# A change to a kernel

A Trainium2 kernel in Tile. Each change is traced through the code before it is run; then its result is given, and at the end why.

## The inputs

From the reference program:

~~~python
D_MODEL = 1024
BATCH = 1
SEQ = 1024
DEPTH = 1
N_MIXERS = 2
N_ATTN_LAYERS = (DEPTH + N_MIXERS - 1) // N_MIXERS
N_FOURIER_LAYERS = DEPTH // N_MIXERS
N_DIFF_HEADS = 8
DIFF_HEAD_DIM = D_MODEL // N_DIFF_HEADS // 2
DIFF_V_DIM = 2 * DIFF_HEAD_DIM
Q_BLOCK = 128
N_FOURIER_GROUPS = 4
FOURIER_GROUP_DIM = D_MODEL // N_FOURIER_GROUPS
N_EXPERT_GROUPS = 4
EXPERTS_PER_GROUP = 4
N_EXPERTS = N_EXPERT_GROUPS * EXPERTS_PER_GROUP
EXPERT_TOP_K = 2
D_EXPERT = D_MODEL // 2
N_ADA = 6
ADA_INIT_SCALE = 0.5
EPS = 1e-6
kernel_name = "hybrid_diffattn_fnet_hmoe_adaln"
_drawn_inputs = setup_inputs
def setup_inputs(seed: int = 0) -> dict:
    key = jax.random.key(seed)
    ks = jax.random.split(key, 24)
    D = D_MODEL
    def nrm(k, shape, scale):
        return jax.random.normal(k, shape, jnp.float32) * scale
    return {
        "x": nrm(ks[0], (BATCH, SEQ, D), 1.0),
        "c": nrm(ks[1], (BATCH, D), 1.0),
        "ada_w": nrm(ks[2], (DEPTH, D, N_ADA * D), ADA_INIT_SCALE * D ** -0.5),
        "ada_b": nrm(ks[3], (DEPTH, N_ADA * D), 0.02),
        "norm_mix": 1.0 + nrm(ks[4], (DEPTH, D), 0.02),
        "norm_ffn": 1.0 + nrm(ks[5], (DEPTH, D), 0.02),
        "attn_w_in": nrm(ks[6], (N_ATTN_LAYERS, D, 3 * D), D ** -0.5),
        "attn_lam_q1": nrm(ks[7], (N_ATTN_LAYERS, DIFF_HEAD_DIM), 0.1),
        "attn_lam_k1": nrm(ks[8], (N_ATTN_LAYERS, DIFF_HEAD_DIM), 0.1),
        "attn_lam_q2": nrm(ks[9], (N_ATTN_LAYERS, DIFF_HEAD_DIM), 0.1),
        "attn_lam_k2": nrm(ks[10], (N_ATTN_LAYERS, DIFF_HEAD_DIM), 0.1),
        "attn_subln": 1.0 + nrm(ks[11], (N_ATTN_LAYERS, DIFF_V_DIM), 0.02),
        "attn_w_out": nrm(ks[12], (N_ATTN_LAYERS, N_DIFF_HEADS * DIFF_V_DIM, D), (N_DIFF_HEADS * DIFF_V_DIM) ** -0.5),
        "fourier_w_in": nrm(ks[13], (N_FOURIER_LAYERS, D, D), D ** -0.5),
        "fourier_w_out": nrm(ks[14], (N_FOURIER_LAYERS, D, D), D ** -0.5),
        "router_group_w": nrm(ks[15], (DEPTH, D, N_EXPERT_GROUPS), D ** -0.5),
        "router_group_b": nrm(ks[16], (DEPTH, N_EXPERT_GROUPS), 0.01),
        "router_expert_w": nrm(ks[17], (DEPTH, D, N_EXPERT_GROUPS, EXPERTS_PER_GROUP), D ** -0.5),
        "router_expert_b": nrm(ks[18], (DEPTH, N_EXPERT_GROUPS, EXPERTS_PER_GROUP), 0.01),
        "expert_w_gate": nrm(ks[19], (DEPTH, N_EXPERTS, D, D_EXPERT), D ** -0.5),
        "expert_w_up": nrm(ks[20], (DEPTH, N_EXPERTS, D, D_EXPERT), D ** -0.5),
        "expert_w_down": nrm(ks[21], (DEPTH, N_EXPERTS, D_EXPERT, D), D_EXPERT ** -0.5),
        "norm_final": 1.0 + nrm(ks[22], (D,), 0.02),
    }
def setup_inputs(seed=0):
    import zlib
    import numpy as np
    out = dict(_drawn_inputs(seed))
    spreads = {}
    factors = {'norm_mix': 8.0,
     'norm_ffn': 5.288,
     'attn_lam_q1': 41.56,
     'attn_lam_k1': 60.744,
     'attn_lam_q2': 8.0,
     'attn_lam_k2': 8.0,
     'attn_subln': 7.882,
     'router_group_b': 8.0,
     'router_expert_b': 8.0,
     'norm_final': 8.038}
    for name, (base, spread) in spreads.items():
        noise = np.random.default_rng([zlib.crc32(name.encode()), seed]).standard_normal(out[name].shape)
        drawn = base * np.exp(spread * noise) if base else spread * noise
        out[name] = __import__('jax').numpy.asarray(drawn.astype(out[name].dtype))
    for name, factor in factors.items():
        out[name] = (out[name] * factor).astype(out[name].dtype)
    return out
~~~

## The kernel

This version passes the check below. Parts that the changes do not touch are left out, as marked.

~~~python
import concourse.bass as bass
import concourse.tile as tile
from concourse import mybir
F32 = mybir.dt.float32
F32R = mybir.dt.float32r
BF = mybir.dt.bfloat16
F16 = mybir.dt.float16
I32 = mybir.dt.int32
AF = mybir.ActivationFunctionType
OP = mybir.AluOpType
AX = mybir.AxisListType
PSUM = bass.MemoryType.PSUM
DRAM = bass.MemoryType.DRAM
P = 128
S = 1024
D = 1024
KT = D // P
TB = S // P
H = 8
DH = 64
G = 4
E = 4
NE = G * E
F = 512
EPS = 1e-6
LAM_INIT = 0.2
PAD_ROWS = P
def f(ap):
    return ap.bitcast(F32)
def build(tc, x, c, ada_w, ada_b, norm_mix, norm_ffn, w_in, lq1, lk1, lq2, lk2, subln, w_out,
# ... lines 31 to 37 left out
    def bcast(row):
        return row.to_broadcast([P, row.shape[-1]])
    const = tc.alloc_tile_pool(name="const", bufs=1)
    dram = tc.alloc_tile_pool(name="dram", bufs=1, space=DRAM)
    od = dram.tile([H, P, S], F32, name="od")
    h2d = dram.tile([S + PAD_ROWS, D], F32, name="h2d")
    accd = dram.tile([S + PAD_ROWS, D], F32, name="accd")
    modd = dram.tile([4, D], F32, name="modd")
# ... lines 46 to 48 left out
    ident = const.tile([P, P], F32, name="ident")
    ones = const.tile([P, P], F32, name="ones")
    onesm = const.tile([P, P], F32, name="onesm")
    epst = const.tile([P, 1], F32, name="epst")
    cols = const.tile([P, 40], F32, name="cols")
    scol = const.tile([P, KT], F32, name="scol")
    shcol = const.tile([P, KT], F32, name="shcol")
    gcol = const.tile([P, 1], F32, name="gcol")
    nlam = const.tile([P, 1], F32, name="nlam")
    L = const.tile([P, TB, 20], F32, name="L")
    hpool = tc.alloc_tile_pool(name="hT", bufs=1)
    hH = hpool.tile([P, KT, S], F32R, name="hH", tag="hH")
    hL = hpool.tile([P, KT, S], F32R, name="hL", tag="hL")
    wpool = tc.alloc_tile_pool(name="w", bufs=2)
    WB = 2
    negd_pool = tc.alloc_tile_pool(name="negd", bufs=1)
    negd = negd_pool.tile([P, 1920], F16, name="negd")
    ps = tc.alloc_tile_pool(name="ps", bufs=1, space=PSUM)
    st = tc.alloc_tile_pool(name="start", bufs=1)
    def ps_s():
        return ps.tile([P, S], F32, name="S", bufs=2)
    def ps_mm():
        return ps.tile([P, 512], F32, name="mm", bufs=2)
    def ps_tp():
        return ps.tile([P, 4, P], F32, name="tp")
    def ps_av():
        return ps.tile([P, 512], F32, name="av")
    LD = 16
    def ld_tile():
        return st.tile([P, D], F32, name="ld", bufs=LD)
    crow = st.tile([8, P], F32, name="crow")
# ... lines 80 to 85 left out
    rows = st.tile([32, P], F32, name="rows")
# ... lines 87 to 89 left out
    NQ = 4
    QC = D // NQ
    KQ = KT // NQ
    adv = ada_w[:, 0:2 * D].rearrange("(k p) (j n) -> p k j n", p=P, j=2)
    aw = {}
    def load_aw(qt):
        for kh in range(0, KT, 2):
            a = ld_tile().rearrange("p (k j n) -> p k j n", k=2, j=2)
            for j in range(2):
                nc.sync.dma_start(a[:, :, j], adv[:, kh:kh + 2, j, qt * QC:(qt + 1) * QC])
            for i in range(2):
                aw[qt, kh + i] = a[:, i]
    Q, K, V = {}, {}, {}
    WS = {}
    def load_raw_w(h, m, raw=None):
        if raw is None:
            raw = wpool.tile([P, KT, P], F32, name="wraw", bufs=2)
        n0 = m * D + h * P
        nc.sync.dma_start(raw, w_in[:, :, n0:n0 + P])
        return raw
    def split_w(h, m, raw, pool=None, eng=nc.gpsimd):
        nb = 1 if pool else 2
        wh = (pool or wpool).tile([P, KT, P], F32R, name="wh", bufs=nb)
        wl = (pool or wpool).tile([P, KT, P], F32R, name="wl", bufs=nb)
        nc.scalar.copy(wh, raw)
        eng.tensor_tensor(wl, raw, f(wh), op=OP.subtract)
        WS[h, m] = (wh, wl)
    def load_split(h, m):
        split_w(h, m, load_raw_w(h, m))
# ... lines 119 to 121 left out
    idn = st.tile([P, P], F32, name="idn")
    nc.gpsimd.iota(idn, pattern=[[-1, P]], base=0, channel_multiplier=1, allow_small_or_imprecise_dtypes=True)
# ... lines 124 to 127 left out
    nc.gpsimd.iota(negd, pattern=[[-1, 1920]], base=896, channel_multiplier=1, allow_small_or_imprecise_dtypes=True)
    condc = const.tile([P, KT], F32, name="condc")
    cond = st.tile([P, KT], F32, name="cond")
# ... lines 131 to 134 left out
    xT = st.tile([P, KT, S], F32, name="xT")
    ss = st.tile([P, TB], F32, name="ss")
    rst = st.tile([P, TB], F32, name="rst")
    def square(t):
        nc.scalar.activation(ps_s(), xb[t], AF.Square, accum_out=ss[:, t:t + 1])
    def macc_step(qt, k):
        a = aw[qt, k]
        if k == 0:
            MA[qt] = st.tile([P, 2, QC], F32, name="macc", bufs=1)
            nc.vector.tensor_scalar(MA[qt], a, condc[:, 0:1], None, op0=OP.mult)
        else:
            nc.vector.scalar_tensor_tensor(MA[qt], a, condc[:, k:k + 1], MA[qt], op0=OP.mult, op1=OP.add)
    MA = {}
# ... lines 148 to 162 left out
        nc.scalar.activation(r, r, AF.Exp, scale=-0.5)
# ... lines 164 to 210 left out
    def chain_mm(pq, h, m, ch, k):
        wh, wl = WS[h, m]
        n = slice(ch * 512, (ch + 1) * 512)
        for i, (w, t) in enumerate(((wh, hH), (wh, hL), (wl, hH))):
            nc.tensor.matmul(pq, w[:, k], t[:, k, n], start=(k == 0 and i == 0), stop=(k == KT - 1 and i == 2))
            yield
    def quarter_chains(qt, ms, at=None):
        for k in range(qt * KQ, (qt + 1) * KQ):
            if at and k == qt * KQ + 1:
                at()
            for i in range(3):
                for m, ch in ms:
                    wh, wl = WS[0, m]
                    w, t = ((wh, hH), (wl, hH), (wh, hL))[i]
                    nc.tensor.matmul(chains[m, ch], w[:, k], t[:, k, ch * 512:(ch + 1) * 512],
                                     start=(k == 0 and i == 0), stop=(k == KT - 1 and i == 2))
# ... lines 227 to 229 left out
    for k in range(KT):
        macc_step(0, k)
    split_w(0, 2, wr[2], st, nc.vector)
    mod_quarter(0)
    for qt in range(NQ):
        if qt + 1 < NQ:
            quarter_chains(qt, order, lambda: mod_quarter(qt + 1))
        else:
            quarter_chains(qt, order[:3])
            quarter_chains(qt, order[3:])
    nc.vector.tensor_scalar(gcol, cols[:, 32:33], 1.0 - LAM_INIT, None, op0=OP.mult)
    lamv = st.tile([P, 4, DH], F32, name="lamv")
    for i, a in enumerate((lq1, lk1, lq2, lk2)):
        nc.sync.dma_start(lamv[:, i], bcast(a))
    lsum = st.tile([P, 2], F32, name="lsum")
    for i in range(2):
        lj = st.tile([P, DH], F32, name="lj")
        nc.vector.tensor_tensor(lj, lamv[:, 2 * i], lamv[:, 2 * i + 1], op=OP.mult)
        nc.vector.tensor_reduce(lsum[:, i:i + 1], lj, axis=AX.X, op=OP.add)
    nc.scalar.activation(lsum, lsum, AF.Exp)
    nc.vector.tensor_tensor(nlam, lsum[:, 1:2], lsum[:, 0:1], op=OP.subtract)
    nc.vector.tensor_scalar(nlam, nlam, LAM_INIT, None, op0=OP.subtract)
    zr = st.tile([P, 256], F32, name="zr")
    nc.gpsimd.memset(zr, 0.0)
    for i in range(4):
        nc.sync.dma_start(h2d[S:S + PAD_ROWS, i * 256:(i + 1) * 256], zr)
        nc.sync.dma_start(accd[S:S + PAD_ROWS, i * 256:(i + 1) * 256], zr)
    st.release()
    at = tc.alloc_tile_pool(name="attn", bufs=1, reuse_waits="tile")
    def evac_q(h, ch, pq):
        sc = DH ** -0.5 * 2.0 ** (h + 1)
        a = at.tile([P, 2, 512], F32R, name="Q", bufs=3)
        nc.scalar.activation(a[0:64, 0], pq[0:64], AF.Copy, scale=sc)
        nc.scalar.activation(a[64:128, 1], pq[64:128], AF.Copy, scale=sc)
        nc.vector.scalar_tensor_tensor(a[64:128, 0], pq[0:64], sc, f(a[0:64, 0]), op0=OP.mult, op1=OP.subtract)
        nc.vector.scalar_tensor_tensor(a[0:64, 1], pq[64:128], sc, f(a[64:128, 1]), op0=OP.mult, op1=OP.subtract)
        Q[h, ch] = a
    def evac_k(h, ch, pk):
        if ch == 0:
            K[h, 0] = at.tile([P, 3, S], F32R, name="K", bufs=2)
        b = K[h, ch] = K[h, 0]
        n = slice(ch * 512, (ch + 1) * 512)
        nc.scalar.copy(b[:, 0, n], pk)
        if h == 0:
            nc.scalar.copy(b[64:128, 1, n], pk[0:64])
            nc.scalar.copy(b[0:64, 2, n], pk[64:128])
        nc.vector.tensor_tensor(b[0:64, 1, n], pk[0:64], f(b[0:64, 0, n]), op=OP.subtract)
        nc.vector.tensor_tensor(b[64:128, 2, n], pk[64:128], f(b[64:128, 0, n]), op=OP.subtract)
        if h:
            nc.gpsimd.tensor_copy(b[64:128, 1, n], f(b[0:64, 0, n]))
            nc.gpsimd.tensor_copy(b[0:64, 2, n], f(b[64:128, 0, n]))
    def evac_v(h, ch, pv):
        vt = at.tile([P, 512], F32, name="vt")
        nc.scalar.copy(vt, pv)
        return vt
    def finish_v(h, ch, vt):
        pt = ps_mm()
        for i in range(4):
            nc.tensor.transpose(pt[:, i * P:(i + 1) * P], vt[:, i * P:(i + 1) * P], ident)
            yield
        v = at.tile([P, 2, 512], F32R, name="V", bufs=4)
        nc.scalar.copy(v[:, 0], pt)
        nc.vector.tensor_tensor(v[:, 1], pt, f(v[:, 0]), op=OP.subtract)
        V[h, ch] = v
    def mm_gen(h, m, ch):
        pq = ps_mm()
        for k in range(KT):
            yield from chain_mm(pq, h, m, ch, k)
        return pq
# ... lines 299 to 324 left out
    def fill(n):
        while n > 0 and fill_q and fill_q[0][0] <= now[0]:
            try:
                next(fill_q[0][1])
                n -= 1
            except StopIteration:
                fill_q.pop(0)
    def until(d, key):
        while key not in d:
            fill(1)
    def qk(h, qb):
# ... lines 336 to 342 left out
        es, rs = [], []
# ... lines 344 to 353 left out
        for m in range(2):
            e = at.tile([P, S], F32, name="E", bufs=4)
            mn = at.tile([P, 1], F32, name="mn", bufs=4)
# ... lines 357 to 359 left out
            sm = at.tile([P, 1], F32, name="sm", bufs=4)
            nc.scalar.activation(e, e, AF.Exp, bias=mn, scale=-1.0, accum_out=sm)
            r = at.tile([P, 1], F32, name="r", bufs=4)
# ... lines 363 to 365 left out
        r2 = at.tile([P, 1], F32, name="r2", bufs=4)
        nc.scalar.activation(es[0], es[0], AF.Copy, scale=rs[0])
        nc.vector.tensor_tensor(r2, rs[1], nlam, op=OP.mult)
        nc.vector.scalar_tensor_tensor(es[0], es[1], r2, es[0], op0=OP.mult, op1=OP.add)
        return es[0]
    AT = {}
    def tr(h, qb, a, kk):
        if qb % 2 == 0 and kk == 0:
            AT[h, qb // 2] = (at.tile([P, KT, 256], F32R, name="aH", bufs=2),
                              at.tile([P, KT, 256], F32R, name="aL", bufs=2))
# ... lines 376 to 381 left out
        with tc.high_priority(offset=60):
            nc.scalar.copy(th[:, kk * 4:kk * 4 + 4, q], pt)
            nc.vector.tensor_tensor(tl[:, kk * 4:kk * 4 + 4, q], pt, f(th[:, kk * 4:kk * 4 + 4, q]), op=OP.subtract)
    def av(h, qp):
# ... lines 386 to 396 left out
        sq = at.tile([P, 256], F32, name="sq", bufs=2)
        nc.scalar.activation(sq, o, AF.Square)
        return h, qp, po, sq
    def av_norm(h, qp, po, sq):
        o = po[:, 0:256]
        ms = po[:, 256:512]
        nc.tensor.matmul(ms, onesm, sq, start=True, stop=True)
        nc.scalar.activation(sq, ms, AF.Ln, bias=epst)
        nc.scalar.activation(sq, sq, AF.Exp, scale=-0.5)
        on = at.tile([P, 256], F32, name="on", bufs=2)
        nc.vector.scalar_tensor_tensor(on, o, gcol, sq, op0=OP.mult, op1=OP.mult)
        nc.sync.dma_start(od[h, :, qp * 256:(qp + 1) * 256], on)
    def mod_gen():
        for j in range(8):
            c0 = 2 * D + j * 512
            acc = at.tile([P, 512], F32, name="macc2")
            aws = []
            for k in range(KT):
                a = at.tile([P, 512], F32, name="aw2", bufs=2)
# ... lines 416 to 421 left out
            bb = at.tile([1, 512], F32, name="bb", tag="aw2", bufs=2)
# ... lines 423 to 427 left out
    A = {}
    q1 = ps_av()
    for k in range(KT):
        for _ in chain_mm(q1, 0, 0, 1, k):
# ... lines 432 to 439 left out
    for ch in range(2):
        for _ in finish_v(0, ch, v0[ch]):
            pass
    evac_q(0, 1, q1)
    start_order.__exit__(None, None, None)
    tc.no_sync_barrier()
    def post_consts():
        cst = at.tile([P, 3, D], F32, name="K", bufs=2)
        g1b, sh2b, s2b = (cst[:, i] for i in range(3))
        nfb = at.tile([P, D], F32, name="V", bufs=4)
        nc.sync.dma_start(g1b, bcast(modd[0:1]))
        nc.sync.dma_start(sh2b, bcast(modd[1:2]))
        nc.sync.dma_start(s2b, bcast(modd[2:3]))
        nc.sync.dma_start(nfb, bcast(norm_ffn))
        nc.vector.scalar_tensor_tensor(s2b, s2b, 1.0, nfb, op0=OP.add, op1=OP.mult)
        return g1b, sh2b, s2b
    def router_bias():
        srow = at.tile([8, P], F32, name="srow", tag="on", bufs=2)
        nc.sync.dma_start(srow, modd[1:2].rearrange("b (k p) -> (b k) p", p=P))
        pt = ps_tp().rearrange("p a b -> p (a b)")
        nc.tensor.transpose(pt[:, 0:8], srow, ident[0:8, 0:8])
        shc = at.tile([P, KT], F32, name="shc", tag="sq", bufs=2)
        nc.vector.tensor_copy(shc, pt[:, 0:8])
        sw = at.tile([P, KT, 20], F32, name="sw", tag="on", bufs=2)
        nc.vector.tensor_tensor(sw, wr20, shc[:, :, None].to_broadcast([P, KT, 20]), op=OP.mult)
        pb = ps_tp().rearrange("p a b -> p (a b)")[:, 0:20]
        for k in range(KT):
            nc.tensor.matmul(pb, ones, sw[:, k], start=(k == 0), stop=(k == KT - 1))
        nc.vector.tensor_tensor(br20, br20, pb, op=OP.add)
    WO = []
    def load_wo(h):
        if not WO:
            WO.append(hpool.tile([P, H, D], F32R, name="woH", tag="hH"))
            WO.append(hpool.tile([P, H, D], F32R, name="woL", tag="hL"))
        wr = wpool.tile([P, D], F32, name="wraw", bufs=2)
        nc.sync.dma_start(wr, w_out[:, h])
        nc.scalar.copy(WO[0][:, h], wr)
        nc.gpsimd.tensor_tensor(WO[1][:, h], wr, f(WO[0][:, h]), op=OP.subtract)
    def post_gen(cst):
        g1b, sh2b, s2b = cst
        st = {}
        def load(t):
            tk = slice(t * P, (t + 1) * P)
            orw = wpool.tile([P, H, P], F32, name="wraw", bufs=2)
            nc.sync.dma_start(orw, od.rearrange("h p t -> p h t")[:, :, tk])
            oH = wpool.tile([P, H, P], F32R, name="wh", bufs=2)
            oL = wpool.tile([P, H, P], F32R, name="wl", bufs=2)
            nc.scalar.copy(oH, orw)
            nc.vector.tensor_tensor(oL, orw, f(oH), op=OP.subtract)
            st[t] = [oH, oL]
        def chunk(t, n):
            oH, oL = st[t][:2]
            ns = slice(n * 512, (n + 1) * 512)
            py = ps_mm()
            for h in range(H):
                for s, (w, wt) in enumerate(((oH, WO[0]), (oH, WO[1]), (oL, WO[0]))):
                    nc.tensor.matmul(py, w[:, h], wt[:, h, ns], start=(h == 0 and s == 0), stop=(h == H - 1 and s == 2))
                    yield
            a, xt, sq, rst = st[t][2:6]
            nc.vector.tensor_tensor(a[:, ns], py, g1b[:, ns], op=OP.mult)
            nc.vector.tensor_tensor(xt[:, ns], xt[:, ns], a[:, ns], op=OP.add)
            nc.vector.tensor_tensor(a[:, ns], xt[:, ns], s2b[:, ns], op=OP.mult)
            nc.scalar.activation(py, xt[:, ns], AF.Square, accum_out=sq[:, n:n + 1])
            if n == 0:
                nc.scalar.activation(sq[:, 0:1], sq[:, 0:1], AF.Identity, scale=1.0 / D, bias=epst)
            else:
                nc.scalar.activation(rst, sq[:, 1:2], AF.Ln, scale=1.0 / D, bias=sq[:, 0:1])
                nc.scalar.activation(rst, rst, AF.Exp, scale=-0.5)
                nc.sync.dma_start(accd[t * P:(t + 1) * P], xt)
        def trans(t, kk, pt=None):
            a = st[t][2]
            if kk == 0:
                st[t].append(at.tile([P, KT, P], F32, name="Q", bufs=3))
            h2T = st[t][6]
            if pt is None:
                pt = ps_tp() if kk == 0 else ps_av().rearrange("p (a b) -> p a b", b=P)
            for i in range(4):
                k = kk * 4 + i
                nc.tensor.transpose(pt[:, i], a[:, k * P:(k + 1) * P], ident)
                yield
            nc.scalar.copy(h2T[:, kk * 4:kk * 4 + 4], pt)
        def write_h2(t):
            a, rst = st[t][2], st[t][5]
            nc.vector.scalar_tensor_tensor(a, a, rst, sh2b, op0=OP.mult, op1=OP.add)
            nc.sync.dma_start(h2d[t * P:(t + 1) * P], a)
        def router(t, ks, pl):
            h2T = st[t][6]
            for k in ks:
                nc.tensor.matmul(pl, h2T[:, k], wr20[:, k], start=(k == 0), stop=(k == KT - 1))
                yield
            if k == KT - 1:
                nc.vector.scalar_tensor_tensor(L[:, t], pl, st[t][5], br20, op0=OP.mult, op1=OP.add)
        def pl_tp():
            return ps_tp().rearrange("p a b -> p (a b)")[:, 0:20]
        load(0)
        for t in range(TB):
            if t + 1 < TB:
                while now[0] < 7 * 8 + 2 * ((t + 1) // 2) + 4 and now[0] < 64:
                    yield
                load(t + 1)
            tg, nb = ("V", 4) if t % 2 else ("Q", 3)
            xt = at.tile([P, D], F32, name="xt", tag="V", bufs=4)
            nc.sync.dma_start(xt, x[t * P:(t + 1) * P])
            st[t] += [at.tile([P, D], F32, name="hrow", tag=tg, bufs=nb), xt,
                      const.tile([P, 2], F32, name="s2", bufs=2), const.tile([P, 1], F32, name="r2", bufs=2)]
            yield from chunk(t, 0)
            if t == 0:
                router_bias()
            if t:
                yield from trans(t - 1, 0)
                yield from trans(t - 1, 1)
            if t < TB - 1:
                yield from chunk(t, 1)
                if t:
                    yield from router(t - 1, range(KT), pl_tp())
                    write_h2(t - 1)
        t = TB - 1
        last_order = tc.manual_schedule(engines={mybir.EngineType.Activation, mybir.EngineType.DVE})
        last_order.__enter__()
        write_h2(t - 1)
        c1 = chunk(t, 1)
        for _ in range(12):
            next(c1)
        yield from trans(t, 0, ps_s()[:, 0:512].rearrange("p (a b) -> p a b", b=P))
        yield from router(t - 1, range(KT), pl_tp())
        for _ in range(11):
            next(c1)
        pl = ps_s()[:, 0:20]
        yield from router(t, range(4), pl)
        for _ in c1:
            pass
        yield from trans(t, 1)
        yield from router(t, range(4, KT), pl)
        write_h2(t)
        last_order.__exit__(None, None, None)
    wr20 = const.tile([P, KT, 20], F32, name="wr20")
    nc.sync.dma_start(wr20[:, :, 0:4], rgw[0].rearrange("(k p) g -> p k g", p=P))
    nc.sync.dma_start(wr20[:, :, 4:20], rew[0].rearrange("(k p) g e -> p k (g e)", p=P))
    br20 = const.tile([P, 20], F32, name="br20")
    nc.sync.dma_start(br20[:, 0:4], bcast(rgb))
    nc.sync.dma_start(br20[:, 4:20], bcast(reb.rearrange("b g e -> b (g e)")))
    seq = [(h, qb) for h in range(H) for qb in range(8)]
    for h in range(1, H):
        fill_q.append(((h - 1) * 8 + (h > 1), gens.get(h) or qkv_gen(h)))
    mods = mod_gen()
    pend = None
    norm_pend = None
    for i, (h, qb) in enumerate(seq):
# ... lines 588 to 590 left out
        if h == H - 1 and qb in (2, 3):
            for j in range(4):
                load_wo((qb - 2) * 4 + j)
            if qb == 3:
                cst = post_consts()
                fill_q.append((7 * 8 + 4, post_gen(cst)))
        if i + 1 < len(seq):
            A[seq[i + 1]] = qk(*seq[i + 1])
# ... lines 599 to 610 left out
        if i >= 2:
            for _ in range(2 if i % 4 == 0 else 1):
                next(mods, None)
        if qb % 2 == 1:
            pend = (h, qb // 2)
# ... lines 616 to 620 left out
    fill(1 << 30)
    at.release()
    ps.release()
    negd_pool.release()
    wpool.release()
    hpool.release()
    mp = tc.alloc_tile_pool(name="moe", bufs=1, reuse_waits="tile")
    mps = tc.alloc_tile_pool(name="moep", bufs=1, space=PSUM, reuse_waits="tile")
    mw = tc.alloc_tile_pool(name="moew", bufs=1, reuse_waits="tile")
    WP = {}
    NP = 12
    NSLOT = 16
    HP = 100
    NRAW = 8
    SPL = (0, 0, 0, 0, 40, 50, 60, 70, 80, 90, 100, 110)
    RAW = {}
    def load_raw(e, i):
        raw = mw.tile([P, 1024], F32, name="wraw", bufs=NRAW)
        if i < 8:
            src = (wg if i % 2 == 0 else wu)[0, e].rearrange("(k p) n -> p k n", p=P)
            hf, kk = i // 4, (i // 2) % 2
            nc.sync.dma_start(raw.rearrange("p (k n) -> p k n", k=4),
                              src[:, kk * 4:kk * 4 + 4, hf * 256:hf * 256 + 256])
        else:
            nc.sync.dma_start(raw, wd[0, e, (i - 8) * P:(i - 7) * P])
        RAW[e, i] = raw
    def split_piece(e, i):
        raw = RAW.pop((e, i))
        high = mw.tile([P, 1024], F32R, name="whi", bufs=NSLOT)
        low = mw.tile([P, 1024], F32R, name="wlo", bufs=NSLOT)
        nc.scalar.copy(high, raw)
        (nc.gpsimd if i in (2, 3) else nc.vector).tensor_tensor(low, raw, f(high), op=OP.subtract)
        WP[e, i] = (high, low)
    nraw, nsplit = [0], [0]
    def raw_to(n):
        while nraw[0] < min(n, NE * NP):
            load_raw(*divmod(nraw[0], NP))
            nraw[0] += 1
    def split_to(n):
        while nsplit[0] < min(n, NE * NP):
            split_piece(*divmod(nsplit[0], NP))
            nsplit[0] += 1
            raw_to(nsplit[0] + NRAW)
    raw_to(NRAW)
    split_to(NSLOT - NP)
    iop = mp.tile([P, P], F32, name="iop", tag="xa")
    nc.gpsimd.iota(iop, pattern=[[1, P]], base=0, channel_multiplier=-1, allow_small_or_imprecise_dtypes=True)
    scr2 = mp.tile([P, D], F32, name="scr2", tag="xb")
    ut = scr2[:, 256:320].bitcast(BF)
    nc.vector.tensor_scalar(ut, iop, 0.0, None, op0=OP.is_gt)
    ob = scr2[:, 320:384].bitcast(BF)
    nc.vector.memset(ob, 1.0)
    io1 = mp.tile([P, 2 * P], BF, name="io1")
    nc.gpsimd.iota(io1, pattern=[[1, 2 * P]], base=1, channel_multiplier=0, allow_small_or_imprecise_dtypes=True)
    pri = mp.tile([P, 4], F32, name="pri")
    nc.gpsimd.iota(pri, pattern=[[-1, 4]], base=4, channel_multiplier=0, allow_small_or_imprecise_dtypes=True)
    pj = mp.tile([P, 1], F32, name="pj")
    nc.gpsimd.iota(pj, pattern=[[0, 1]], base=S, channel_multiplier=1, allow_small_or_imprecise_dtypes=True)
    njn = mp.tile([P, 1], F32, name="njn")
    nc.gpsimd.iota(njn, pattern=[[0, 1]], base=0, channel_multiplier=-1, allow_small_or_imprecise_dtypes=True)
    g2b = mp.tile([P, D], F32, name="g2b")
    nc.scalar.dma_start(g2b, bcast(modd[3:4]))
    v = nc.vector
    scr = mp.tile([P, D], F32, name="scr", tag="yo")
    used = [0]
    def rtile(n, *shape, dt=F32):
        m = 1
        for d in shape:
            m *= d
        w = m if dt == F32 else m // 2
        a = scr[:, used[0]:used[0] + w]
        used[0] += w
        assert used[0] <= D
        if dt != F32:
            a = a.bitcast(dt)
        if len(shape) == 1:
            return a
        names = ["d%d" % i for i in range(len(shape))]
        return a.rearrange("p (%s) -> p %s" % (" ".join(names), " ".join(names)),
                           **{k: d for k, d in zip(names[1:], shape[1:])})
    prib = pri[:, None, :].to_broadcast([P, TB, 4])
    def onehot_max(name, src, mx):
        v.tensor_reduce(mx, src, axis=AX.X, op=OP.max)
        o = rtile(name, TB, 4)
        wm = rtile(name + "w", TB)
        v.tensor_tensor(o, src, mx[:, :, None].to_broadcast([P, TB, 4]), op=OP.is_equal)
        v.tensor_tensor(o, o, prib, op=OP.mult)
        v.tensor_reduce(wm, o, axis=AX.X, op=OP.max)
        v.tensor_tensor(o, o, wm[:, :, None].to_broadcast([P, TB, 4]), op=OP.is_equal)
        return o
    gl = L[:, :, 0:4]
    el = L[:, :, 4:20].rearrange("p t (g e) -> p t g e", g=G)
    gmax = rtile("gmax", TB)
    oG = onehot_max("oG", gl, gmax)
    ge = rtile("ge", TB, 4)
    v.tensor_tensor(ge, gl, gmax[:, :, None].to_broadcast([P, TB, 4]), op=OP.subtract)
    nc.scalar.activation(ge, ge, AF.Exp)
    gw = rtile("gw", TB)
    v.tensor_reduce(gw, ge, axis=AX.X, op=OP.add)
    v.reciprocal(gw, gw)
    oGb = oG[:, :, :, None].to_broadcast([P, TB, G, E])
    t16 = rtile("t16", TB, G, E)
    v.tensor_tensor(t16, el, oGb, op=OP.mult)
    es = rtile("es", TB, E)
    v.tensor_reduce(es, t16.rearrange("p t g e -> p t e g"), axis=AX.X, op=OP.add)
    m1 = rtile("m1", TB)
    o1 = onehot_max("o1", es, m1)
    lim = rtile("lim", TB, E)
    v.tensor_scalar(lim, o1, 0.5, -3.0e38, op0=OP.subtract, op1=OP.mult)
    v.tensor_tensor(es, es, lim, op=OP.min)
    m2 = rtile("m2", TB)
    o2 = onehot_max("o2", es, m2)
    d2 = rtile("d2", TB)
    v.tensor_tensor(d2, m2, m1, op=OP.subtract)
    nc.scalar.activation(d2, d2, AF.Exp)
    w1 = rtile("w1", TB)
    v.tensor_scalar(w1, d2, 1.0, None, op0=OP.add)
    v.reciprocal(w1, w1)
    v.tensor_tensor(w1, w1, gw, op=OP.mult)
    v.tensor_tensor(d2, d2, w1, op=OP.mult)
    ew = rtile("ew", TB, E)
    t4 = rtile("t4", TB, E)
    v.tensor_tensor(ew, o1, w1[:, :, None].to_broadcast([P, TB, E]), op=OP.mult)
    v.tensor_tensor(t4, o2, d2[:, :, None].to_broadcast([P, TB, E]), op=OP.mult)
    v.tensor_tensor(ew, ew, t4, op=OP.add)
    v.tensor_tensor(t4, o1, o2, op=OP.add)
    gates = rtile("gates", TB, G, E)
    v.tensor_tensor(gates, oGb, ew[:, :, None, :].to_broadcast([P, TB, G, E]), op=OP.mult)
    mk = rtile("mk", TB, G, E)
    v.tensor_tensor(mk, oGb, t4[:, :, None, :].to_broadcast([P, TB, G, E]), op=OP.mult)
    mkb = rtile("mkb", TB, NE, dt=BF)
    v.tensor_copy(mkb, mk.rearrange("p t g e -> p t (g e)"))
    ppos = mps.tile([P, TB, NE], F32, name="idx")
    nc.tensor.matmul(ppos, ut, mkb, start=True, stop=False)
    for t in range(TB - 1):
        nc.tensor.matmul(ppos[:, t + 1:], ob, mkb[:, t:t + 1].to_broadcast([P, TB - 1 - t, NE]),
                         start=False, stop=(t == TB - 2))
    pos1 = mp.tile([P, TB, NE], F32, name="pos1")
    v.scalar_tensor_tensor(pos1, ppos, 1.0, mk.rearrange("p t g e -> p t (g e)"), op0=OP.add, op1=OP.mult)
    pcnt = mps.tile([P, NE], F32, name="idx")
    for t in range(TB):
        nc.tensor.matmul(pcnt, ob, mkb[:, t], start=(t == 0), stop=(t == TB - 1))
    cnt = mp.tile([P, NE], I32, name="cnt")
    v.tensor_copy(cnt, pcnt)
    aux = mp.tile([P, TB, NE, 6], BF, name="aux")
    ti = scr2[:, 0:P].rearrange("p (t e) -> p t e", t=TB)
    nc.gpsimd.iota(ti, pattern=[[0, TB], [0, NE]], base=0, channel_multiplier=1,
                   allow_small_or_imprecise_dtypes=True)
    v.tensor_copy(aux[:, :, :, 0], ti)
    ti2 = scr2[:, P:2 * P].rearrange("p (t e) -> p t e", t=TB)
    nc.gpsimd.iota(ti2, pattern=[[P, TB], [0, NE]], base=-S, channel_multiplier=0,
                   allow_small_or_imprecise_dtypes=True)
    v.tensor_copy(aux[:, :, :, 1], ti2)
    v.memset(aux[:, :, :, 2], 1.0)
    gr = gates.rearrange("p t g e -> p t (g e)")
    for i in range(3):
        v.tensor_copy(aux[:, :, :, 3 + i], gr)
        if i < 2:
            v.tensor_tensor(gr, gr, aux[:, :, :, 3 + i], op=OP.subtract)
    def slots(e, nb, base=None):
        eng = nc.gpsimd if base is None else v
        oh = mp.tile([P, TB, 2 * P], BF, name="oh")
        n = nb * P
        if base is None:
            for t in range(TB):
                eng.tensor_scalar(oh[:, t, :n], io1[:, :n], pos1[:, t, e:e + 1], None, op0=OP.is_equal)
        else:
            for t in range(TB):
                v.tensor_scalar(oh[:, t, :n], io1[:, :n], base, pos1[:, t, e:e + 1], op0=OP.add, op1=OP.is_equal)
        return oh
    def slots_mm(e, nb, oh):
        pi = mps.tile([P, 2, 6], F32, name="idx")
        for b in range(nb):
            for t in range(TB):
                nc.tensor.matmul(pi[:, b], oh[:, t, b * P:(b + 1) * P], aux[:, t, e], start=(t == 0), stop=(t == TB - 1))
        ax = mp.tile([P, 2, 6], F32, name="ax", bufs=2)
        v.tensor_copy(ax[:, :nb], pi[:, :nb])
        tt = mp.tile([P, 2, 4], F32, name="tt", bufs=4)
        idx = mp.tile([P, 2], I32, name="ix", bufs=4)
        v.tensor_scalar(tt[:, :nb, 0], ax[:, :nb, 2], njn, pj, op0=OP.mult, op1=OP.add)
        v.tensor_tensor(tt[:, :nb, 1], ax[:, :nb, 0], ax[:, :nb, 1], op=OP.add)
        v.tensor_tensor(idx[:, :nb], tt[:, :nb, 0], tt[:, :nb, 1], op=OP.add)
        v.tensor_tensor(tt[:, :nb, 2], ax[:, :nb, 3], ax[:, :nb, 4], op=OP.add)
        v.tensor_tensor(tt[:, :nb, 3], tt[:, :nb, 2], ax[:, :nb, 5], op=OP.add)
        return idx, tt
    def gather(idx, b, tag):
        xg = mp.tile([P, D], F32, name="xg" + tag, tag=tag)
        nc.gpsimd.indirect_dma_start(out=xg, out_offset=None, in_=h2d,
                                     in_offset=bass.IndirectOffsetOnAxis(ap=idx[:, b:b + 1], axis=0))
        return xg
    def xpose(xg, XT=None):
        if XT is None:
            XT = mp.tile([P, 2, KT, P], F32R, name="XT", bufs=2)
        for kk in range(2):
            pt = mps.tile([P, 4, P], F32, name="xt", bufs=2)
            for i in range(4):
                k = kk * 4 + i
                nc.tensor.transpose(pt[:, i], xg[:, k * P:(k + 1) * P], ident)
                yield
            r = slice(kk * 4, kk * 4 + 4)
            with tc.high_priority(offset=HP):
                nc.scalar.copy(XT[:, 0, r], pt)
                v.tensor_tensor(XT[:, 1, r], pt, f(XT[:, 0, r]), op=OP.subtract)
        return XT
    def run(g):
        try:
            while True:
                next(g)
        except StopIteration as r:
            return r.value
    def block(e, XT, idx, tt, b, hooks=()):
        hooks = list(hooks)
        count = [0]
        py = [mps.tile([P, 512], F32, name="py%d" % i) for i in range(2)]
        def step():
            while hooks and hooks[0][0] <= count[0]:
                hooks.pop(0)[1]()
            count[0] += 1
        def gu(hf):
            pg = mps.tile([P, 2, 256], F32, name="gu", bufs=2)
            for k in range(KT):
                for xi, wi in ((0, 0), (0, 1), (1, 0)):
                    for i in range(2):
                        step()
                        nc.tensor.matmul(pg[:, i], XT[:, xi, k], WP[e, hf * 4 + (k // 4) * 2 + i][wi].rearrange("p (k n) -> p k n", k=4)[:, k % 4],
                                         start=(k == 0 and xi == 0 and wi == 0 and i == 0),
                                         stop=(k == KT - 1 and xi == 1 and i == 1), skip_group_check=True)
                        yield
            sl = mp.tile([P, 256], F32, name="sl")
            with tc.high_priority(offset=HP):
                nc.scalar.activation(sl, pg[:, 0], AF.Silu)
                v.scalar_tensor_tensor(sl, sl, tt[:, b, 3:4], pg[:, 1], op0=OP.mult, op1=OP.mult)
            return sl
        def hid(sl):
            ph = mps.tile([P, 2, P], F32, name="tp")
            for i in range(2):
                nc.tensor.transpose(ph[:, i], sl[:, i * P:(i + 1) * P], ident)
            hT = mp.tile([P, 2, 2, P], F32R, name="hid", bufs=2)
            with tc.high_priority(offset=HP):
                nc.scalar.copy(hT[:, 0], ph)
                v.tensor_tensor(hT[:, 1], ph, f(hT[:, 0]), op=OP.subtract)
            return hT
        def down(hf, hT):
            for n in range(2):
                ns = slice(n * 512, (n + 1) * 512)
                for i in range(2):
                    for xi, wi in ((0, 0), (0, 1), (1, 0)):
                        step()
                        nc.tensor.matmul(py[n], hT[:, xi, i], WP[e, 8 + hf * 2 + i][wi][:, ns],
                                         start=(hf == 0 and i == 0 and xi == 0 and wi == 0),
                                         stop=(hf == 1 and i == 1 and xi == 1), skip_group_check=True)
        s0 = run(gu(0))
        g1 = gu(1)
        for _ in range(20):
            next(g1)
        h0 = hid(s0)
        s1 = run(g1)
        down(0, h0)
        h1 = hid(s1)
        for count[0] in (200, 201):
            step()
        down(1, h1)
        yo = mp.tile([P, D], F32, name="yo")
        v.tensor_tensor(yo[:, 0:512], py[0], g2b[:, 0:512], op=OP.mult)
        nc.scalar.copy(yo[:, 512:1024], py[1])
        nc.gpsimd.tensor_tensor(yo[:, 512:1024], yo[:, 512:1024], g2b[:, 512:1024], op=OP.mult)
        nc.gpsimd.indirect_dma_start(out=accd, out_offset=bass.IndirectOffsetOnAxis(ap=idx[:, b:b + 1], axis=0),
                                     in_=yo, in_offset=None, compute_op=OP.add)
    ns = {0: slots_mm(0, 2, slots(0, 2))}
    XG = {(0, 0): gather(ns[0][0], 0, "xa"), (0, 1): gather(ns[0][0], 1, "xb")}
    ns[1] = slots_mm(1, 2, slots(1, 2))
    XT = run(xpose(XG[0, 0]))
    XG[1, 0] = gather(ns[1][0], 0, "xa")
    bs = mp.tile([P, 1], F32, name="bs")
    moe_order = tc.manual_schedule(engines={mybir.EngineType.Activation, mybir.EngineType.DVE})
    moe_order.__enter__()
    cnts = [nc.values_load(cnt[0:1, e:e + 1], min_val=0, max_val=S) for e in range(NE)]
    for e in range(NE):
        idx, tt = ns[e]
        n = cnts[e]
        hooks = []
        if e + 1 < NE:
            xp = [None]
            def xpose_half(e=e, xp=xp):
                if xp[0] is None:
                    xp[0] = xpose(XG[e + 1, 0])
                    for _ in range(4):
                        next(xp[0])
                else:
                    xp[0] = run(xp[0])
            hooks += [(90, xpose_half), (200, xpose_half)]
        if e + 2 < NE:
            oh = slots(e + 2, 2)
            def smm(e=e, oh=oh):
                ns[e + 2] = slots_mm(e + 2, 2, oh)
            def gat(e=e):
                XG[e + 2, 0] = gather(ns[e + 2][0], 0, "xa")
            hooks += [(107, smm), (201, gat)]
        s0 = nsplit[0]
        for j in range(NP):
            hooks.append((SPL[j], lambda j=j: split_to(s0 + j + 1)))
        hooks.sort(key=lambda hk: hk[0])
        block(e, XT, idx, tt, 0, hooks)
        tc.no_sync_barrier()
        with tc.If(n > P):
            block(e, run(xpose(XG[e, 1], XT)), idx, tt, 1)
            tc.no_sync_barrier()
            with tc.If(n > 2 * P):
                v.memset(bs, float(2 * P))
                with tc.For_i(2 * P, n, P):
                    ix, tx = slots_mm(e, 1, slots(e, 1, base=bs))
                    xc = gather(ix, 0, "yo")
                    block(e, run(xpose(xc, XT)), ix, tx, 0)
                    v.tensor_scalar(bs, bs, float(P), None, op0=OP.add)
        if e + 1 < NE:
            XG[e + 1, 1] = gather(ns[e + 1][0], 1, "xb")
            XT = xp[0]
    moe_order.__exit__(None, None, None)
    mw.release()
    mps.release()
    mp.release()
    fp = tc.alloc_tile_pool(name="fin", bufs=3)
    nfin = fp.tile([P, D], F32, name="nfin", bufs=1)
    nc.scalar.dma_start(nfin, bcast(norm_final.rearrange("(b n) -> b n", b=1)))
    for t in range(TB):
        xa = fp.tile([P, D], F32, name="xa")
        nc.sync.dma_start(xa, accd[t * P:(t + 1) * P])
        jk = fp.tile([P, D], F32, name="jk")
        s3 = fp.tile([P, 1], F32, name="s3")
        nc.scalar.activation(jk, xa, AF.Square, accum_out=s3)
        nc.scalar.activation(s3, s3, AF.Ln, scale=1.0 / D, bias=epst)
        nc.scalar.activation(s3, s3, AF.Exp, scale=-0.5)
# ... lines 953 to 958 left out
_INS = ["x", "c", "ada_w", "ada_b", "norm_mix", "norm_ffn", "attn_w_in", "attn_lam_q1", "attn_lam_k1",
        "attn_lam_q2", "attn_lam_k2", "attn_subln", "attn_w_out", "router_group_w", "router_group_b",
        "router_expert_w", "router_expert_b", "expert_w_gate", "expert_w_up", "expert_w_down", "norm_final"]
def kernel(**inputs):
# ... lines 963 to 967 left out
    for name in _INS:
        a = np.ascontiguousarray(inputs[name])
        arrays["in_" + name] = a
        args.append(nc.dram_tensor("in_" + name, a.shape, mybir.dt.from_np(a.dtype), kind="ExternalInput").ap())
    o = nc.dram_tensor("out_0", (1, S, D), F32, kind="ExternalOutput").ap()
# ... lines 973 to 977 left out
~~~

## The check

Each version is built for the chip and then run in the instruction-level simulator with its race detector on. The run must end, and the outputs must be finite and agree with the reference within bounds. A version can fail by a data race, a semaphore race, a deadlock, NaN or inf, wrong values, a read of memory that it has not written, or a refusal by the build. The simulator fills memory that was never written with NaN and refuses most reads of bytes that still belong to an earlier tile. Tile gives a tile its slot at its first write; tiles of one tag take their slots in the order in which the code first writes them, while other ready work may be reordered; a deadlock over slots is found when the kernel is built.

## Change 1, to the kernel above

~~~diff
--- before.py
+++ after.py
@@ -256,6 +256,8 @@
         nc.sync.dma_start(accd[S:S + PAD_ROWS, i * 256:(i + 1) * 256], zr)
     st.release()
     at = tc.alloc_tile_pool(name="attn", bufs=1, reuse_waits="tile")
+    for tag, w, nb in (("Q", D, 3), ("K", 3 * S, 2), ("V", D, 4)):
+        at.tile([P, w], F32R, name=tag, bufs=nb)
     def evac_q(h, ch, pq):
         sc = DH ** -0.5 * 2.0 ** (h + 1)
         a = at.tile([P, 2, 512], F32R, name="Q", bufs=3)
@@ -466,6 +468,7 @@
         for k in range(KT):
             nc.tensor.matmul(pb, ones, sw[:, k], start=(k == 0), stop=(k == KT - 1))
         nc.vector.tensor_tensor(br20, br20, pb, op=OP.add)
+    moe_order = tc.manual_schedule(engines={mybir.EngineType.Activation, mybir.EngineType.DVE})
     WO = []
     def load_wo(h):
         if not WO:
@@ -554,24 +557,23 @@
                     yield from router(t - 1, range(KT), pl_tp())
                     write_h2(t - 1)
         t = TB - 1
-        last_order = tc.manual_schedule(engines={mybir.EngineType.Activation, mybir.EngineType.DVE})
-        last_order.__enter__()
+        moe_order.__enter__()
         write_h2(t - 1)
         c1 = chunk(t, 1)
         for _ in range(12):
             next(c1)
         yield from trans(t, 0, ps_s()[:, 0:512].rearrange("p (a b) -> p a b", b=P))
         yield from router(t - 1, range(KT), pl_tp())
-        for _ in range(11):
-            next(c1)
+        for _ in c1:
+            yield
         pl = ps_s()[:, 0:20]
         yield from router(t, range(4), pl)
-        for _ in c1:
-            pass
         yield from trans(t, 1)
         yield from router(t, range(4, KT), pl)
-        write_h2(t)
-        last_order.__exit__(None, None, None)
+        a = st[t][2]
+        nc.scalar.activation(a, a, AF.Copy, scale=st[t][5])
+        nc.gpsimd.tensor_tensor(a, a, sh2b, op=OP.add)
+        nc.sync.dma_start(h2d[t * P:(t + 1) * P], a)
     wr20 = const.tile([P, KT, 20], F32, name="wr20")
     nc.sync.dma_start(wr20[:, :, 0:4], rgw[0].rearrange("(k p) g -> p k g", p=P))
     nc.sync.dma_start(wr20[:, :, 4:20], rew[0].rearrange("(k p) g e -> p k (g e)", p=P))
@@ -634,6 +636,9 @@
     NRAW = 8
     SPL = (0, 0, 0, 0, 40, 50, 60, 70, 80, 90, 100, 110)
     RAW = {}
+    for tag, dt, nb, skip in (("wlo", F32R, NSLOT, 1), ("whi", F32R, NSLOT, 10), ("wraw", F32, NRAW, 1)):
+        for _ in range(skip):
+            mw.tile([P, 1024], dt, name=tag, bufs=nb)
     def load_raw(e, i):
         raw = mw.tile([P, 1024], F32, name="wraw", bufs=NRAW)
         if i < 8:
@@ -645,12 +650,16 @@
             nc.sync.dma_start(raw, wd[0, e, (i - 8) * P:(i - 7) * P])
         RAW[e, i] = raw
     def split_piece(e, i):
-        raw = RAW.pop((e, i))
+        split_hi(e, i)
+        split_lo(e, i)
+    def split_hi(e, i):
         high = mw.tile([P, 1024], F32R, name="whi", bufs=NSLOT)
         low = mw.tile([P, 1024], F32R, name="wlo", bufs=NSLOT)
-        nc.scalar.copy(high, raw)
-        (nc.gpsimd if i in (2, 3) else nc.vector).tensor_tensor(low, raw, f(high), op=OP.subtract)
+        nc.scalar.copy(high, RAW[e, i])
         WP[e, i] = (high, low)
+    def split_lo(e, i):
+        high, low = WP[e, i]
+        (nc.gpsimd if i in (2, 3) else nc.vector).tensor_tensor(low, RAW.pop((e, i)), f(high), op=OP.subtract)
     nraw, nsplit = [0], [0]
     def raw_to(n):
         while nraw[0] < min(n, NE * NP):
@@ -662,7 +671,6 @@
             nsplit[0] += 1
             raw_to(nsplit[0] + NRAW)
     raw_to(NRAW)
-    split_to(NSLOT - NP)
     iop = mp.tile([P, P], F32, name="iop", tag="xa")
     nc.gpsimd.iota(iop, pattern=[[1, P]], base=0, channel_multiplier=-1, allow_small_or_imprecise_dtypes=True)
     scr2 = mp.tile([P, D], F32, name="scr2", tag="xb")
@@ -708,77 +716,92 @@
         v.tensor_reduce(wm, o, axis=AX.X, op=OP.max)
         v.tensor_tensor(o, o, wm[:, :, None].to_broadcast([P, TB, 4]), op=OP.is_equal)
         return o
+    def first_max(name, src, mx):
+        v.tensor_reduce(mx, src, axis=AX.X, op=OP.max)
+        o = rtile(name, TB, 4)
+        wm = rtile(name + "w", TB)
+        v.tensor_tensor(o, src, mx[:, :, None].to_broadcast([P, TB, 4]), op=OP.is_equal)
+        yield o
+        v.tensor_tensor(o, o, prib, op=OP.mult)
+        v.tensor_reduce(wm, o, axis=AX.X, op=OP.max)
+        yield
+        v.tensor_tensor(o, o, wm[:, :, None].to_broadcast([P, TB, 4]), op=OP.is_equal)
+        yield
+    aux = mp.tile([P, TB, NE, 6], BF, name="aux")
+    ti = scr2[:, 0:P].rearrange("p (t e) -> p t e", t=TB)
+    nc.gpsimd.iota(ti, pattern=[[0, TB], [0, NE]], base=0, channel_multiplier=1,
+                   allow_small_or_imprecise_dtypes=True)
+    nc.gpsimd.tensor_copy(aux[:, :, :, 0], ti)
+    ti2 = scr2[:, P:2 * P].rearrange("p (t e) -> p t e", t=TB)
+    nc.gpsimd.iota(ti2, pattern=[[P, TB], [0, NE]], base=-S, channel_multiplier=0,
+                   allow_small_or_imprecise_dtypes=True)
+    nc.gpsimd.tensor_copy(aux[:, :, :, 1], ti2)
+    nc.gpsimd.memset(aux[:, :, :, 2], 1.0)
     gl = L[:, :, 0:4]
     el = L[:, :, 4:20].rearrange("p t (g e) -> p t g e", g=G)
-    gmax = rtile("gmax", TB)
-    oG = onehot_max("oG", gl, gmax)
+    gmax, gw, m1, m2, d2, w1 = (rtile(n, TB) for n in ("gmax", "gw", "m1", "m2", "d2", "w1"))
+    fm = first_max("oG", gl, gmax)
+    oG = next(fm)
     ge = rtile("ge", TB, 4)
     v.tensor_tensor(ge, gl, gmax[:, :, None].to_broadcast([P, TB, 4]), op=OP.subtract)
     nc.scalar.activation(ge, ge, AF.Exp)
-    gw = rtile("gw", TB)
-    v.tensor_reduce(gw, ge, axis=AX.X, op=OP.add)
-    v.reciprocal(gw, gw)
+    next(fm)
+    next(fm)
     oGb = oG[:, :, :, None].to_broadcast([P, TB, G, E])
     t16 = rtile("t16", TB, G, E)
     v.tensor_tensor(t16, el, oGb, op=OP.mult)
+    v.tensor_scalar(ut, iop, 0.0, None, op0=OP.is_gt)
     es = rtile("es", TB, E)
     v.tensor_reduce(es, t16.rearrange("p t g e -> p t e g"), axis=AX.X, op=OP.add)
-    m1 = rtile("m1", TB)
-    o1 = onehot_max("o1", es, m1)
+    v.tensor_reduce(gw, ge, axis=AX.X, op=OP.add)
+    fm = first_max("o1", es, m1)
+    o1 = next(fm)
+    v.reciprocal(gw, gw)
+    next(fm)
+    next(fm)
     lim = rtile("lim", TB, E)
     v.tensor_scalar(lim, o1, 0.5, -3.0e38, op0=OP.subtract, op1=OP.mult)
     v.tensor_tensor(es, es, lim, op=OP.min)
-    m2 = rtile("m2", TB)
-    o2 = onehot_max("o2", es, m2)
-    d2 = rtile("d2", TB)
+    fm = first_max("o2", es, m2)
+    o2 = next(fm)
     v.tensor_tensor(d2, m2, m1, op=OP.subtract)
     nc.scalar.activation(d2, d2, AF.Exp)
-    w1 = rtile("w1", TB)
+    next(fm)
+    v.memset(ob, 1.0)
+    next(fm)
+    t4 = rtile("t4", TB, E)
+    v.tensor_tensor(t4, o1, o2, op=OP.add)
     v.tensor_scalar(w1, d2, 1.0, None, op0=OP.add)
-    v.reciprocal(w1, w1)
-    v.tensor_tensor(w1, w1, gw, op=OP.mult)
-    v.tensor_tensor(d2, d2, w1, op=OP.mult)
-    ew = rtile("ew", TB, E)
-    t4 = rtile("t4", TB, E)
-    v.tensor_tensor(ew, o1, w1[:, :, None].to_broadcast([P, TB, E]), op=OP.mult)
-    v.tensor_tensor(t4, o2, d2[:, :, None].to_broadcast([P, TB, E]), op=OP.mult)
-    v.tensor_tensor(ew, ew, t4, op=OP.add)
-    v.tensor_tensor(t4, o1, o2, op=OP.add)
-    gates = rtile("gates", TB, G, E)
-    v.tensor_tensor(gates, oGb, ew[:, :, None, :].to_broadcast([P, TB, G, E]), op=OP.mult)
-    mk = rtile("mk", TB, G, E)
-    v.tensor_tensor(mk, oGb, t4[:, :, None, :].to_broadcast([P, TB, G, E]), op=OP.mult)
     mkb = rtile("mkb", TB, NE, dt=BF)
-    v.tensor_copy(mkb, mk.rearrange("p t g e -> p t (g e)"))
+    v.tensor_tensor(mkb.rearrange("p t (g e) -> p t g e", g=G), oGb, t4[:, :, None, :].to_broadcast([P, TB, G, E]),
+                    op=OP.mult)
     ppos = mps.tile([P, TB, NE], F32, name="idx")
     nc.tensor.matmul(ppos, ut, mkb, start=True, stop=False)
     for t in range(TB - 1):
         nc.tensor.matmul(ppos[:, t + 1:], ob, mkb[:, t:t + 1].to_broadcast([P, TB - 1 - t, NE]),
                          start=False, stop=(t == TB - 2))
+    v.reciprocal(w1, w1)
+    v.tensor_tensor(w1, w1, gw, op=OP.mult)
+    v.tensor_tensor(d2, d2, w1, op=OP.mult)
     pos1 = mp.tile([P, TB, NE], F32, name="pos1")
-    v.scalar_tensor_tensor(pos1, ppos, 1.0, mk.rearrange("p t g e -> p t (g e)"), op0=OP.add, op1=OP.mult)
+    v.scalar_tensor_tensor(pos1, ppos, 1.0, mkb, op0=OP.add, op1=OP.mult)
     pcnt = mps.tile([P, NE], F32, name="idx")
     for t in range(TB):
         nc.tensor.matmul(pcnt, ob, mkb[:, t], start=(t == 0), stop=(t == TB - 1))
     cnt = mp.tile([P, NE], I32, name="cnt")
-    v.tensor_copy(cnt, pcnt)
-    aux = mp.tile([P, TB, NE, 6], BF, name="aux")
-    ti = scr2[:, 0:P].rearrange("p (t e) -> p t e", t=TB)
-    nc.gpsimd.iota(ti, pattern=[[0, TB], [0, NE]], base=0, channel_multiplier=1,
-                   allow_small_or_imprecise_dtypes=True)
-    v.tensor_copy(aux[:, :, :, 0], ti)
-    ti2 = scr2[:, P:2 * P].rearrange("p (t e) -> p t e", t=TB)
-    nc.gpsimd.iota(ti2, pattern=[[P, TB], [0, NE]], base=-S, channel_multiplier=0,
-                   allow_small_or_imprecise_dtypes=True)
-    v.tensor_copy(aux[:, :, :, 1], ti2)
-    v.memset(aux[:, :, :, 2], 1.0)
+    gates = rtile("gates", TB, G, E)
     gr = gates.rearrange("p t g e -> p t (g e)")
-    for i in range(3):
-        v.tensor_copy(aux[:, :, :, 3 + i], gr)
-        if i < 2:
-            v.tensor_tensor(gr, gr, aux[:, :, :, 3 + i], op=OP.subtract)
-    def slots(e, nb, base=None):
-        eng = nc.gpsimd if base is None else v
+    def gate_parts():
+        ew = rtile("ew", TB, E)
+        v.tensor_tensor(ew, o1, w1[:, :, None].to_broadcast([P, TB, E]), op=OP.mult)
+        v.tensor_tensor(t4, o2, d2[:, :, None].to_broadcast([P, TB, E]), op=OP.mult)
+        v.tensor_tensor(ew, ew, t4, op=OP.add)
+        v.tensor_tensor(gates, oGb, ew[:, :, None, :].to_broadcast([P, TB, G, E]), op=OP.mult)
+        for i in range(3):
+            v.tensor_copy(aux[:, :, :, 3 + i], gr)
+            if i < 2:
+                v.tensor_tensor(gr, gr, aux[:, :, :, 3 + i], op=OP.subtract)
+    def slots(e, nb, base=None, eng=nc.gpsimd):
         oh = mp.tile([P, TB, 2 * P], BF, name="oh")
         n = nb * P
         if base is None:
@@ -886,14 +909,23 @@
         nc.gpsimd.tensor_tensor(yo[:, 512:1024], yo[:, 512:1024], g2b[:, 512:1024], op=OP.mult)
         nc.gpsimd.indirect_dma_start(out=accd, out_offset=bass.IndirectOffsetOnAxis(ap=idx[:, b:b + 1], axis=0),
                                      in_=yo, in_offset=None, compute_op=OP.add)
-    ns = {0: slots_mm(0, 2, slots(0, 2))}
+    oh = slots(0, 2, eng=v)
+    gate_parts()
+    ns = {0: slots_mm(0, 2, oh)}
     XG = {(0, 0): gather(ns[0][0], 0, "xa"), (0, 1): gather(ns[0][0], 1, "xb")}
-    ns[1] = slots_mm(1, 2, slots(1, 2))
+    v.tensor_copy(cnt, pcnt)
+    oh = slots(1, 2, eng=v)
+    for i in range(NRAW):
+        split_hi(0, i)
+    for i in range(NRAW):
+        split_lo(0, i)
+    nsplit[0] = NRAW
+    raw_to(2 * NRAW)
     XT = run(xpose(XG[0, 0]))
+    ns[1] = slots_mm(1, 2, oh)
     XG[1, 0] = gather(ns[1][0], 0, "xa")
+    split_to(NP)
     bs = mp.tile([P, 1], F32, name="bs")
-    moe_order = tc.manual_schedule(engines={mybir.EngineType.Activation, mybir.EngineType.DVE})
-    moe_order.__enter__()
     cnts = [nc.values_load(cnt[0:1, e:e + 1], min_val=0, max_val=S) for e in range(NE)]
     for e in range(NE):
         idx, tt = ns[e]
@@ -916,9 +948,8 @@
             def gat(e=e):
                 XG[e + 2, 0] = gather(ns[e + 2][0], 0, "xa")
             hooks += [(107, smm), (201, gat)]
-        s0 = nsplit[0]
         for j in range(NP):
-            hooks.append((SPL[j], lambda j=j: split_to(s0 + j + 1)))
+            hooks.append((SPL[j], lambda j=j, e=e: split_to(NP * e + NSLOT - NP + j + 1)))
         hooks.sort(key=lambda hk: hk[0])
         block(e, XT, idx, tt, 0, hooks)
         tc.no_sync_barrier()
~~~

### Trace

1. The diff, hunk by hunk.
 - `attn`: one extra, never-written tile for each of the tags Q, K and V.
 - `moe_order` is created earlier. `last_order` is dropped, and `moe_order.__enter__()` now runs in `post_gen` at `t = TB - 1`. The rest of `c1` yields. The last `write_h2` becomes an ACT scale plus a GpSimd add.
 - `mw`: unwritten `wlo`, `whi` and `wraw` tiles (1, 10, 1).
 - `split_piece` is split into `split_hi` and `split_lo`, and the early `split_to(NSLOT - NP)` is removed.
 - Routing: `first_max` is a generator, `aux` moves early and onto GpSimd, `mk` is dropped, `mkb` is written directly, and the gates move into `gate_parts`. `v.tensor_copy(cnt, pcnt)` leaves its place beside the `pcnt` matmuls.
 - Start of MoE: `slots` on DVE, new split order, `cnt` copied after the first `slots_mm` and the gathers. The old `moe_order.__enter__()` before the expert loop is removed.
 - Hooks: `split_to(NP * e + NSLOT - NP + j + 1)`.

2. Do the unwritten tiles take space or slots? Sizes are `D`, `3 * S` and `D` floats, equal to the tiles already under Q, K and V. The `mw` ones equal `[P, 1024]`. A tile gets its slot at its first write and these have none, so no tag grows and no slot is held.

3. Last tile of `post_gen`. `c1` yields 24 times (8 heads by 3). Twelve are taken, then `trans(t, 0)` and `router(t - 1)`, then `for _ in c1: yield` runs the other 12 and the tail that writes `a`, `xt`, `rst`. `pl = ps_s()[:, 0:20]` takes the second of two S slots. `router(t, range(4), pl)` reads the first half of `h2T`, written by `trans(t, 0)`. `trans(t, 1)` reads `a[:, 512:]`, written by the tail just before. Each read has its writer ahead of it.

4. New final write: `nc.scalar.activation(a, a, AF.Copy, scale=st[t][5])` computes `a * rst`, then GpSimd adds `sh2b`. Both GpSimd operands are in SBUF, so the ban on PSUM does not arise. The value equals `a * rst + sh2b`, as `write_h2` gave. The store to `h2d` follows.

5. `first_max`: the first `next` does the max and the equality, the second the priority product and max, the third the final equality. For oG there are 3 calls before `oGb` is used; for o1, 3 before `lim`; for o2, 3 before `t4 = o1 + o2`. The values match `onehot_max`. `ut` and `ob` are written twice with the same values, since their earlier lines remain.

6. Scratch use of `scr`: 48 + 40 + 32 + 128 + 32 + 40 + 32 + 40 + 32 + 64 + 128 + 32 = 648 columns, below `assert used[0] <= D`. `mkb` holds 0 or 1, exact in bf16, and it enters `pos1` as the SBUF operand beside `ppos` in PSUM: one PSUM tensor input, which is legal.

7. Weight pieces. `split_hi`/`split_lo` cover pieces 0 to 7, `raw_to(16)` reuses raw slots that `split_lo` frees, and `split_to(NP)` covers 8 to 11 and loads up to raw 19. At e = 0 the targets are 5 to 16, so j = 0..7 do nothing and j = 8..11 split pieces 12 to 15 into `whi` slots 12 to 15. At e = 1 the targets are 17 to 28: pieces 16 to 19 at count 0 take the slots of pieces 0 to 3, whose readers are in expert 0's blocks already emitted. At e = 15 the `min(n, NE * NP)` stops at 192. Every piece is split before its matmul.

8. Tag "idx" in `mps`. The pool has `bufs=1` and all three users, `ppos`, `pcnt` and `pi`, pass no `bufs`, so there is one slot. Are its releases in an order that DVE can follow? `ppos` is read by `v.scalar_tensor_tensor(pos1, ppos, ...)`, emitted before `pcnt` is written. That closes: `pcnt` follows it.

9. Next user: `pcnt` is written by 8 matmuls `nc.tensor.matmul(pcnt, ob, mkb[:, t], ...)`. Its only reader is `v.tensor_copy(cnt, pcnt)`. A tile's release depends on all its accessors, so the slot stays with `pcnt` until that copy runs. The code order is now:
 - `oh = slots(0, 2, eng=v)` and `gate_parts()`, on DVE;
 - `ns = {0: slots_mm(0, 2, oh)}`, which creates `pi` under name "idx", issues matmuls into it, then `v.tensor_copy(ax[:, :nb], pi[:, :nb])` and five more DVE operations;
 - the two gathers;
 - `v.tensor_copy(cnt, pcnt)`.
 The `pi` matmuls need the slot that the `cnt` copy frees, while the `ax` copy, ahead of it on DVE, needs the `pi` matmuls.

10. Is DVE free to run the `cnt` copy first? Before the change this stretch lay outside any `manual_schedule` that lists DVE, and the copy stood before `slots_mm` anyway. Now `moe_order`, with `engines={Activation, DVE}`, is entered inside `post_gen`. That generator is exhausted by `fill(1 << 30)` at the latest, before `mp` and `mps` are made, and `moe_order.__exit__` comes only after the expert loop. So DVE keeps the written order here: `ax` copy, then `cnt` copy. The cycle is `cnt` copy after `ax` copy (DVE order), `ax` copy after `pi` matmuls (data), `pi` matmuls after the release of `pcnt` (slot), release after `cnt` copy. No step can go first, and it does not depend on timing or on the data.

11. Could another PSUM slot serve? The other tags are `xt` (2), `py0`, `py1`, `gu` (2) and `tp`; with `idx` that is 8 banks of 8. The slot belongs to the tag in any case.

12. Remaining places. `oh` has one slot too: `slots(1, 2, eng=v)` writes it after the matmuls of `slots_mm(0)`, which are emitted earlier, so that chain runs forward. `iop` ("xa") and `scr2` ("xb") have all their readers before the gathers that reuse those tags. `scr` ("yo") is last used in `gate_parts`, before block 0 writes `yo`. The three gate parts of `aux` are written in `gate_parts()` before the `slots_mm(0)` matmuls read them. `values_load(cnt...)` follows the copy. The name and use of `manual_schedule` are the basis of step 10.

13. Weighing. Arithmetic, operands, weight slots and the last tile close. One fault remains, the single "idx" slot held by `pcnt` while the in-order DVE queue places `pcnt`'s only reader behind a reader of the next "idx" tile. It is met on every schedule that keeps the written DVE order. The forecast is a deadlock over slots, most likely found when the kernel is built.

Verdict before the run: it deadlocks (chance of passing: 7 in 100).

### Result

The version deadlocked.

~~~text
DeadlockException: Deadlock detected!
Tile idx_7176 (needed by I-7177, InstMatmult from kernel.py::818) is waiting for a slot of tag 'idx' (without tag= or offset=, a tile's tag is its name) of pool 'moep' (bufs=1); all of that tag's slots are held by idx_7148.
Tile wraw_7252 (needed by I-7253, InstDMACopy from kernel.py::650) is waiting for a slot of tag 'wraw' (without tag= or offset=, a tile's tag is its name) of pool 'moew' (bufs=8); all of that tag's slots are held by wraw_7066, wraw_7068, wraw_7070, wraw_7072, wraw_7074, wraw_7076, wraw_7078, wraw_7080.
If the tiles on a line above must be live at the same time, raise bufs= for their tag or give some of them another tag.
  line 1004, in kernel: with tile.TileContext(nc) as tc:
~~~

## Trying a fix

Steps 9 and 10 found it: idx_7148 is `pcnt`, idx_7176 the `pi` of `slots_mm(0, 2, oh)`, waiting under bufs=1. The eight held wraw tiles are its consequence: `split_lo` stands behind the same stuck DVE work. The `cnt` copy must precede `slots_mm`.

~~~diff
--- before.py
+++ after.py
@@ -912,7 +912,7 @@
     oh = slots(0, 2, eng=v)
     gate_parts()
+    v.tensor_copy(cnt, pcnt)
     ns = {0: slots_mm(0, 2, oh)}
     XG = {(0, 0): gather(ns[0][0], 0, "xa"), (0, 1): gather(ns[0][0], 1, "xb")}
-    v.tensor_copy(cnt, pcnt)
     oh = slots(1, 2, eng=v)
     for i in range(NRAW):
~~~

The copy needs only the `pcnt` matmuls, which need `mkb` and the slot that `pos1` frees, all earlier on DVE. So idx goes to `pi` and the `ax` copy follows; `split_lo` then frees the wraw slots in order. No tile or byte is added. The remaining risk is a later fault hidden by this build failure, in the expert loop under the longer manual order. Chance of passing: 85 in 100.

The patched version passed the check.

The deadlock is gone and the patched version passed, though it was not run on a chip. It cures the fault and keeps the rest of the change. Only the copy's late place, behind the first `slots_mm` and the two gathers, is given up. The copy could also stand beside the `pcnt` matmuls. "behind the same stuck DVE work" holds for six of the eight pieces: 2 and 3 subtract on GpSimd, held up likely by the slot order of `wlo`.

## Why change 1 failed

The deciding rule is that of slots: a tile of a single-slot tag can be written only when the last access to the tile before it can be ordered. It comes from the account of Tile under "The check" and from the message. That `manual_schedule` holds DVE to the written order is inferred from its name and agrees with both runs. Before the change, the copy stood beside its matmuls, ahead of `slots_mm`, and no manual schedule that lists DVE was in force there.

On a chip. The build stops while the instructions are being ordered, so no program exists and nothing reaches a chip.

The trace in hindsight. The forecast was right: it named a deadlock over slots, found when the kernel is built. Steps 8 to 10 decided it, and they hold. Step 10 rests on the name and use of `manual_schedule`, as step 12 admits; the runs agree with it. Step 2's view that unwritten tiles hold no slot fits the message, which lists eight held raw tiles and one waiting. The trace did not foresee the wraw line, which went with the ring. The patched version keeps the changes of steps 3 to 7 and passes.

To carry over. Where an engine keeps the written order, check that each of its accesses to a tile precedes, on that engine, every operation that depends on the tile which must wait for that slot. For a tag of one slot that is the next tile of the tag. Check this both when an access is moved and when a manual schedule is extended over it.
